# A change to a kernel

A Trainium2 kernel in raw Bass. Each change is traced through the code before it is run; then its result is given, and at the end why.

## The inputs

From the reference program:

~~~python
D_MODEL = 1024
BATCH = 1
SEQ = 256
DEPTH = 2
N_MIXERS = 2
N_GLA_LAYERS = (DEPTH + 1) // 2
N_DIFF_LAYERS = DEPTH // 2
RMS_EPS = 1e-6
GLA_HEADS = 4
GLA_DK = D_MODEL // 2 // GLA_HEADS
GLA_DV = D_MODEL // GLA_HEADS
GLA_GATE_RANK = 16
GLA_TAU = 16.0
GLA_CHUNK = 64
GLA_QK = GLA_HEADS * GLA_DK
GLA_V = GLA_HEADS * GLA_DV
GLA_IN = 2 * GLA_QK + 2 * GLA_V + GLA_GATE_RANK
DIFF_HEADS = D_MODEL // 128
DIFF_DH = 64
DIFF_DV = 2 * DIFF_DH
DIFF_QK = 2 * DIFF_HEADS * DIFF_DH
DIFF_VW = DIFF_HEADS * DIFF_DV
DIFF_IN = 2 * DIFF_QK + DIFF_VW
ROPE_DIMS = DIFF_DH // 4
ROPE_THETA = 500000.0
Q_BLOCK = 128
PEER_HEADS = 8
PEER_NKEYS = 128
PEER_N_EXPERTS = PEER_NKEYS * PEER_NKEYS
PEER_DKEY = 128
PEER_TOPK = 16
PEER_TOKEN_BLOCK = 128
kernel_name = "hybrid_gla_diffattn_peer"
_drawn_inputs = setup_inputs
def setup_inputs(seed: int = 0) -> dict:
    key = jax.random.key(seed)
    ks = jax.random.split(key, 24)
    f32 = jnp.float32
    D = D_MODEL
    def nrm(k, shape, scale):
        return jax.random.normal(k, shape, f32) * scale
    x = jax.random.normal(ks[0], (BATCH, SEQ, D), f32)
    positions = jnp.broadcast_to(jnp.arange(SEQ, dtype=jnp.int32)[None, :], (BATCH, SEQ))
    return {
        "x": x,
        "positions": positions,
        "norm_mix": 1.0 + nrm(ks[1], (DEPTH, D), 0.02),
        "norm_ffn": 1.0 + nrm(ks[2], (DEPTH, D), 0.02),
        "norm_final": 1.0 + nrm(ks[3], (D,), 0.02),
        "gla_w_in": nrm(ks[4], (N_GLA_LAYERS, D, GLA_IN), D ** -0.5),
        "gla_w_gate_up": nrm(ks[5], (N_GLA_LAYERS, GLA_GATE_RANK, GLA_QK), GLA_GATE_RANK ** -0.5),
        "gla_b_gate": nrm(ks[6], (N_GLA_LAYERS, GLA_QK), 0.1),
        "gla_norm": 1.0 + nrm(ks[7], (N_GLA_LAYERS, GLA_HEADS, GLA_DV), 0.02),
        "gla_w_out": nrm(ks[8], (N_GLA_LAYERS, GLA_V, D), GLA_V ** -0.5),
        "diff_w_in": nrm(ks[9], (N_DIFF_LAYERS, D, DIFF_IN), D ** -0.5),
        "diff_lambda_q1": nrm(ks[10], (N_DIFF_LAYERS, DIFF_DH), 0.1),
        "diff_lambda_k1": nrm(ks[11], (N_DIFF_LAYERS, DIFF_DH), 0.1),
        "diff_lambda_q2": nrm(ks[12], (N_DIFF_LAYERS, DIFF_DH), 0.1),
        "diff_lambda_k2": nrm(ks[13], (N_DIFF_LAYERS, DIFF_DH), 0.1),
        "diff_norm": 1.0 + nrm(ks[14], (N_DIFF_LAYERS, DIFF_HEADS, DIFF_DV), 0.02),
        "diff_w_out": nrm(ks[15], (N_DIFF_LAYERS, DIFF_VW, D), DIFF_VW ** -0.5),
        "peer_w_query": nrm(ks[16], (DEPTH, D, PEER_HEADS * 2 * PEER_DKEY), D ** -0.5),
        "peer_sub_keys": nrm(ks[17], (DEPTH, PEER_HEADS, 2, PEER_NKEYS, PEER_DKEY), PEER_DKEY ** -0.5),
        "peer_u": nrm(ks[18], (DEPTH, PEER_N_EXPERTS, D), D ** -0.5),
        "peer_v": nrm(ks[19], (DEPTH, PEER_N_EXPERTS, D), PEER_HEADS ** -0.5),
    }
def setup_inputs(seed=0):
    import zlib
    import numpy as np
    out = dict(_drawn_inputs(seed))
    spreads = {}
    factors = {'norm_final': 3.006, 'diff_lambda_q1': 6.422, 'diff_norm': 3.406}
    for name, (base, spread) in spreads.items():
        noise = np.random.default_rng([zlib.crc32(name.encode()), seed]).standard_normal(out[name].shape)
        drawn = base * np.exp(spread * noise) if base else spread * noise
        out[name] = __import__('jax').numpy.asarray(drawn.astype(out[name].dtype))
    for name, factor in factors.items():
        out[name] = (out[name] * factor).astype(out[name].dtype)
    return out
~~~

## The kernel

This version passes the check below. Parts that the changes do not touch are left out, as marked.

~~~python
import math
from contextlib import ExitStack
import numpy as np
import concourse.bass as bass
from concourse import mybir
P = 128
D = 1024
KD = D // P
SEQ = 256
NT = SEQ // P
EPS = 1e-6
NEG = -3.0e38
# ... lines 13 to 15 left out
DH, DDH, DDV = 8, 64, 128
ROPE, THETA = 16, 500000.0
PH, NK, TOPK = 8, 128, 16
HP = 2 * PH
SLOTS = PH * TOPK
PICKS = NT * SLOTS
NEXP = NK * NK
DIAGS = 8
LIST = 2 * TOPK
LISTS = SLOTS // LIST
TILES = 2 * NT
ROWS = TILES * SLOTS
FILL_NS = 1000
START = (0, 128, 256, 384)
BASE = (134, 262)
FINAL = 434
LANDED = 4
AHEAD = 7
TICKS = ROWS + LANDED + 4
IN_T, IN_STEP, TURN = 5, 0.65, 1.5
HEAD = 3
IN_END = [IN_T + KD * IN_STEP * (b + 1) + (TURN if b > 3 else 0) for b in range(6)]
ATT_T = IN_END[5] + TURN
NORM_O = ATT_T + (DH + 1) * HEAD + 1
OUT_T = NORM_O + 3
OUT_END = [OUT_T + 1 + KD * IN_STEP * (b + 1) for b in range(2)]
FFN_T = OUT_END[1] + 1
Q_T, Q_STEP = FFN_T + 4.5, 0.3
Q_END = [Q_T + 4 * KD * Q_STEP * (b + 1) for b in range(4)]
SEARCH_T, PAIR_T = Q_END[0] + 3, 16
SEARCH = [0, 17, 34, 52, 66, 84, 100, 112] + [t + SEARCH_T + PAIR_T * b for t in BASE for b in range(LISTS)]
SEARCH[10], SEARCH[11] = BASE[1] + 2, BASE[1] + IN_END[1] + 2
GATE_LAG, SETTLE_FIRST = 4, 5
FIVE_T = 11
ADD_T, HN2_T = (8, 13), 15
QUERY_T, QUERY_TICKS = {1: 11, 2: 20, 3: 28, 4: 42, 5: 57, 6: 74, 7: 90}, 14
TURN2_T = 24
UNITS = (("q", 0), ("q", 1), ("k", 0), ("k", 1), ("v", 0), ("v", 1), ("r", 0), ("r", 1), ("v", 2), ("out", 0),
         ("out", 1), ("v", 3), ("query", 0), ("scores", 0), ("r", 2), ("r", 3), ("out", 2), ("out", 3), ("query", 1), ("scores", 1), ("query", 2),
         ("query", 3), ("scores", 2), ("query", 4), ("scores", 3), ("query", 5), ("scores", 4),
         ("query", 6), ("scores", 5), ("query", 7), ("scores", 6), ("scores", 7))
def query_ticks(n):
# ... lines 58 to 73 stand in the diff
A_AT, A_ST, A_KN = (2560, 0), (3072, 512, 1536), 4096
A_QRY, A_SC = 2560, (3072, 3584, 0, 512)
A_HN, A_CAND, A_EQ = 26624, 28672, 29184
# ... lines 77 to 87 stand in the diff
        if n < len(FIRST):
            at = FIRST[n]
        elif n < SLOTS:
            at = EARLY[(n - len(FIRST)) % len(EARLY)]
        else:
            at = LATE[(n - SLOTS) % len(LATE)]
        home.append(at)
        turn.append(used.get(at, 0))
        before.append(last.get(at, -1))
        used[at], last[at] = used.get(at, 0) + 1, n
    return home, turn, before
# ... lines 99 to 104 stand in the diff
    return sum(k <= n for k in ADDED)
def trunk_kernel(nc, x, x_t, gains_t, positions, norm_ffn, norm_final,
                 gla_in, gla_low, gla_w_gate_up, gla_out,
                 diff_in, lq1, lk1, lq2, lk2, diff_out,
                 peer_query, peer_keys_t, peer_uv, out):
    f32, f32r, bf16 = mybir.dt.float32, mybir.dt.float32r, mybir.dt.bfloat16
    i32, u32 = mybir.dt.int32, mybir.dt.uint32
    ALU, ACT, AX = mybir.AluOpType, mybir.ActivationFunctionType, mybir.AxisListType
    ctx = ExitStack()
    with ctx:
        def sb(name, shape, dt=f32):
            return ctx.enter_context(nc.sbuf_tensor(name, shape, dt))
        sems = {}
        def S(name):
            if name not in sems:
                sems[name] = ctx.enter_context(nc.semaphore(name))
            return sems[name]
        arena = sb("arena", [P, 32768])
        h = sb("h", [P, NT, D])
        hnT = sb("hnT", [P, NT, KD, P])
        raw = sb("raw", [P, 4, D])
        ident = sb("ident", [P, P])
        iota = sb("iota", [P, TOPK])
        causalT = sb("causalT", [P, P])
        causal_add = sb("causal_add", [P, P])
        hrows = sb("hrows", [P, NT, D])
        gains = sb("gains", [P, 36])
        stat = sb("stat", [P, 64])
# ... lines 133 to 139 left out
        spare = sb("spare", [P, ROW])
# ... lines 141 to 143 left out
        def ar(off, n):
            return arena[:, off:off + n]
        def unit_bank(kind, n):
            return 4 + (UNITS.index((kind, n)) + 1) % 4
        G_MIX, G_GLA, G_DIFF, G_BG = 0, 16, 24, 32
        ST_SS, ST_V, ST_Y, ST_T, ST_DEC = 0, 8, 16, 24, 32
        words = hnT[:].rearrange("p m k t -> p (m k t)")
        dots, acts, weights, places = (words[:, k * PICKS:(k + 1) * PICKS] for k in range(4))
        diags = g_e3
# ... lines 153 to 158 left out
        def pair(n):
            at = HOME[n]
            if at in ("raw0", "raw1"):
                return raw[:].rearrange("p u d -> p (u d)")[:, int(at[3:]) * ROW:(int(at[3:]) + 1) * ROW]
            if at == "spare":
                return spare[:]
# ... lines 165 to 170 left out
            return pair(n)[:, D:ROW]
        def wait_landed(engine, n):
            engine.wait_ge(S(f"pair_loaded_{HOME[n]}"), 16 * (TURNS[n] + 1))
        g_z, g_t, g_cum, g_x = (raw[:, u, :] for u in range(4))
        g_e1, g_e4, g_e2 = g_z, g_t, g_x
        g_ones = hrows[:, 0, :]
        block = ctx.enter_context(nc.Block())
        @block.sync
        def _(sp):
            for m in range(NT):
                sp.dma_start(h[:, m, :], x[0, m * P:(m + 1) * P, :]).then_inc(S(f"x{m}_loaded"), 16)
            sp.dma_start(hnT[:].rearrange("p m k t -> p (m k t)"), x_t).then_inc(S("xt_loaded"), 16)
            for half, loaded in ((0, "win_top_loaded"), (1, "win_bottom_loaded")):
                c0 = half * WBLK // 2
                sp.dma_start(ar(c0, WBLK // 2), gla_in[0][:, c0:c0 + WBLK // 2]).then_inc(S(loaded), 16)
            for j, lq in enumerate((lq1, lk1, lq2, lk2)):
                sp.dma_start(rt[:, 256 + 64 * j:256 + 64 * j + DDH], lq.broadcast_to([P, DDH])
                             ).then_inc(S("lam_loaded"), 16)
            sp.wait_ge(S("gate_done"), 1)
            sp.dma_start(hrows[:, 1, :], norm_ffn[0].rearrange("(a n) -> a n", a=1).broadcast_to([P, D])
                         ).then_inc(S("gffn_loaded"), 16)
            sp.dma_start(ar(A_KEYT, HP * P), peer_keys_t[0]).then_inc(S("keys_loaded"), 16)
            for blk in range(4):
                sp.wait_ge(S(("v_done", "r_done")[blk // 2]), NT + blk % 2 + 1)
                sp.dma_start(ar(A_WQ + blk * WBLK, WBLK), peer_query[0, blk]).then_inc(S(f"wq_loaded{blk}"), 16)
            sp.wait_ge(S("scores_done"), 4 * NT)
            sp.dma_start(ar(A_KEYT1, HP * P), peer_keys_t[1]).then_inc(S("keys1_loaded"), 16)
            sp.dma_start(ar(A_GAIN, D), norm_ffn[1].rearrange("(a n) -> a n", a=1).broadcast_to([P, D])
# ... lines 199 to 212 stand in the diff
                load_halves(m, 16, peer_query[1], 4)
            sp.wait_ge(S("ffn1_rows"), NT)
            sp.dma_start(ar(A_GAIN, D), norm_final.rearrange("(a n) -> a n", a=1).broadcast_to([P, D])
                         ).then_inc(S("gfinal_loaded"), 16)
            sp.wait_ge(S("out_ready"), 1)
            sp.dma_start(out[0, 0:P, :], ar(A_FINAL, D)).then_inc(S("out_stored"), 16)
            sp.wait_ge(S("out_ready"), 2)
            sp.dma_start(out[0, P:2 * P, 0:512], ar(A_FINAL + D, 512)).then_inc(S("out_stored"), 16)
            sp.wait_ge(S("out_stored"), 16 * 2)
            sp.wait_ge(S("last_stored"), 16)
        @block.gpsimd
        def _(pool):
            pool.memset(ident[:], 0.0).then_inc(S("const0"), 1)
            pool.wait_ge(S("const0"), 1)
            pool.affine_select(out=ident[:], in_=ident[:], compare_op=ALU.not_equal, fill=1.0,
                               base=0, pattern=[[-1, P]], channel_multiplier=1
                               ).then_inc(S("ident_ready"), 1)
            pool.dma_start(w_glr[:].rearrange("p k n -> p (k n)"), gla_low).then_inc(S("glr_loaded"), 16)
            pool.wait_ge(S("xt_loaded"), 16)
            pool.wait_ge(S("small_loaded"), 16 * 2)
            for blk in range(1, 6):
                pool.dma_start(ar(blk * WBLK, WBLK), gla_in[blk]).then_inc(S(f"win_loaded{blk}"), 16)
            for blk in range(2):
                pool.dma_start(work[:, blk * WBLK:(blk + 1) * WBLK], gla_out[blk]).then_inc(S(f"wout_loaded{blk}"), 16)
            pool.memset(causalT[:], 1.0).then_inc(S("const0"), 1)
            pool.memset(causal_add[:], 0.0).then_inc(S("const0"), 1)
            pool.iota(iota[:], [[1, TOPK]], base=0, channel_multiplier=0,
# ... lines 240 to 250 left out
            for n in range(ROWS):
                if n == 0:
                    pool.wait_ge(S("first_listed"), 1)
                elif n == TOPK:
                    pool.wait_ge(S("listed"), 1)
                elif n % LIST == 0:
                    pool.wait_ge(S("listed"), n // LIST + 1)
                if n == FIRST.index(4096):
                    pool.wait_ge(S("kv_done"), 3)
                if n == len(FIRST) + EARLY.index("work0"):
                    pool.wait_ge(S("out_done"), 3)
                if n == len(FIRST) + EARLY.index("work2"):
# ... lines 263 to 265 left out
                if BEFORE[n] in ADDED:
                    pool.wait_ge(S("v_added"), added_to(BEFORE[n]))
                elif BEFORE[n] >= 0:
                    pool.wait_ge(S("v_used"), summed_to(BEFORE[n]))
                o = n % PICKS
# ... lines 271 to 275 left out
        def _(pe):
# ... lines 277 to 282 left out
            def unit(kind, n):
                u = UNITS.index((kind, n))
# ... lines 285 to 301 left out
            def turned_heads(kind, n, beside=None):
                blk = "qk".index(kind)
# ... lines 304 to 306 left out
                for j in range(2):
                    for k in range(KD):
                        if n == 0 and blk == 0 and j == 0 and k % 4 == 0:
                            pe.wait_ge(S("win_bottom_loaded" if k else "win_top_loaded"), 16)
                        w = ar(blk * WBLK + k * 512 + (2 * n + j) * P, P)
# ... lines 312 to 316 left out
            def rows(kind, n, beside={}):
                m, half = n // 2, n % 2
                dst = unit(kind, n)
                if kind == "out":
                    w = work[:, half * WBLK:(half + 1) * WBLK]
                    loaded = f"wout_loaded{half}"
                else:
                    blk = {"v": 2, "r": 4}[kind] + half
                    w = ar(blk * WBLK, WBLK)
# ... lines 326 to 337 left out
            def gla_scores():
                pe.wait_ge(S("klT_ready"), 1)
                for m in range(NT):
                    for hh in range(GH):
                        last = nc.tensor.transpose(bank(2 + m)[:, hh * P:(hh + 1) * P],
                                                   g_e4[:, hh * SEQ + m * P:hh * SEQ + (m + 1) * P], ident[:])
# ... lines 344 to 365 left out
            def gla_out(m):
# ... lines 367 to 382 left out
                last.then_inc(S("gla_o_done"), 1)
            def o_transposes(m):
                if m == 0:
                    pe.wait_ge(S("aT_ready"), NT)
                for k in range(KD):
# ... lines 388 to 390 left out
                    last = nc.tensor.transpose(bank_all[:, c:c + P], ar(A_R + m * D + k * P, P), ident[:])
                    if k % 4 == 3:
                        last.then_inc(S("o_transposed"), 1)
            def hn2_transposes(m):
                for k in range(KD):
                    if k % 4 == 0:
                        pe.wait_ge(S("hn2_ready"), 2 * m + k // 4 + 1)
                    last = nc.tensor.transpose(bank_all[:, 2 * BANK + k * P:2 * BANK + (k + 1) * P],
                                               hrows[:, m, k * P:(k + 1) * P], ident[:])
                    if k % 4 == 3:
                        last.then_inc(S("hn2_transposed"), 1)
            def query(m, b, beside=None):
# ... lines 403 to 406 left out
                for g in range(4):
                    for k in range(KD):
                        if n in QUERY_T:
                            at(QUERY_T[n] + query_ticks(n) * (KD * g + k + 1) / (4 * KD))
                        last = nc.tensor.matmul(dst[:, g * P:(g + 1) * P], ar(A_WQ + b * WBLK + k * 512 + g * P, P),
# ... lines 412 to 423 left out
                last.then_inc(S("scores_done"), 1)
            def expert_sum(n):
                tile = n // SLOTS
                if n % SLOTS == 0 and tile >= NT:
                    pe.wait_ge(S("h_updated"), 2 * (tile - NT + 1))
                if n == 0:
                    pe.wait_ge(S("states_ready"), 3)
                pe.wait_ge(S("diag_ready"), summed_to(n))
                wait_landed(pe, n)
                slot = (summed_to(n) - 1) % DIAGS
                for half in range(2):
                    last = nc.tensor.matmul(bank(2 * (tile % NT) + half),
                                            diags[:, slot * P:(slot + 1) * P],
                                            v_row(n)[:, half * 512:(half + 1) * 512],
                                            start=(n % SLOTS == 0), stop=(n % SLOTS == SLOTS - 1))
                    if n == ROWS - 1 and half == 0:
                        last.then_inc(S("half_summed"), 1)
                last.then_inc(S("v_used"), 1)
            summed = 0
            def at(t):
                nonlocal summed
                while summed < ROWS and SUM_T[summed] < int(t):
                    if summed not in ADDED:
                        expert_sum(summed)
                    summed += 1
            halves = 0
            def block1(t, dst):
                nonlocal halves
# ... lines 452 to 460 stand in the diff
                        halves += 1
            def turn(src, b, done):
                for k in range(KD):
                    last = nc.tensor.transpose(bank_all[:, b * BANK + k * P:b * BANK + (k + 1) * P],
                                               src[:, k * P:(k + 1) * P], ident[:])
                last.then_inc(S(done), 1)
            def diff(m, t):
                def scores(n):
                    hh = n % DH
                    if n % DH:
                        pe.wait_ge(S("s_evicted"), n)
                    for half in range(2):
                        r0 = half * DDH
                        last = nc.tensor.matmul(
                            bank(6 + half)[:, 0:(m + 1) * P],
                            x1(X_QT, hh * P, P)[r0:r0 + DDH, :],
                            arena[r0:r0 + DDH, A_KT + hh * SEQ:A_KT + hh * SEQ + (m + 1) * P],
                            start=True, stop=True)
                    last.then_inc(S("s_done"), 1)
                def attn_transposes(n):
                    pe.wait_ge(S("attn_ready"), n + 1)
                    if n >= 2:
                        pe.wait_ge(S("attnT_ready"), n - 1)
                    for kt in range(m + 1):
                        last = nc.tensor.transpose(bank(2 * m + n % 2)[:, kt * P:(kt + 1) * P],
                                                   x1(X_ATT, n % 2 * 256 + kt * P, P), ident[:])
                    last.then_inc(S("attn_transposed"), 1)
                def outputs(n):
# ... lines 489 to 496 left out
                first = m * DH
                for k in range(DH + 2):
                    at(t + HEAD * k)
                    if k < DH:
                        scores(first + k)
                    if k >= 2:
                        outputs(first + k - 2)
                    at(t + HEAD * k + 1)
                    if 1 <= k <= DH:
                        attn_transposes(first + k - 1)
            def layer1(m):
                t = BASE[m]
# ... lines 509 to 512 left out
                turn(x1(X_HX), 4, "mix_turned")
                at(t + IN_T)
                pe.wait_ge(S("mix_T"), m + 1)
                for b in range(6):
                    if b == 4:
                        at(t + IN_END[3])
                        pe.wait_ge(S("rope_ready"), 2 * m + 1)
                        turn(x1(X_Q), 6, "q_turned")
# ... lines 521 to 526 left out
                turn(x1(X_K), 6, "k_turned")
                at(t + ATT_T)
                pe.wait_ge(S("in1_evicted"), 6 * m + 6)
                pe.wait_ge(S("k_T"), m + 1)
                diff(m, t + ATT_T)
                at(t + OUT_T)
                pe.wait_ge(S("o1_rows"), m + 1)
                turn(x1(X_O), 6, "o1_turned")
                at(t + OUT_T + 1)
                pe.wait_ge(S("o1_T"), m + 1)
                for b in range(2):
                    block1(t + OUT_END[b] - KD * IN_STEP, bank(4 + b))
                at(t + FFN_T + 3)
                pe.wait_ge(S("ffn1_rows"), m + 1)
                turn(hrows[:, m, :], 6, "ffn1_turned")
                at(t + Q_T)
                pe.wait_ge(S("ffn1_T"), m + 1)
                for b in range(4):
                    query1(m, b, t + Q_END[b] - 4 * KD * Q_STEP)
                at(t + Q_END[3] + 1)
                scores1(m, 3)
            def scores1(m, b):
                pe.wait_ge(S("keys1_loaded"), 16)
                pe.wait_ge(S("qry1_evicted"), 4 * m + b + 1)
                for g in range(4 * b, 4 * b + 4):
                    last = nc.tensor.matmul(bank(4 + b)[:, g % 4 * P:(g % 4 + 1) * P], x1(X_QRY, g * P, P),
                                            ar(A_KEYT1 + g * P, P), start=True, stop=True)
                last.then_inc(S("scores1_done"), 1)
# ... lines 555 to 565 stand in the diff
                        scores1(m, b - 1)
                last.then_inc(S("half_used"), 2)
                halves += 2
            def first_query(half):
                pe.wait_ge(S("wq_loaded0"), 16)
                pe.wait_ge(S("hn2T_ready"), 2)
                dst = bank(unit_bank("query", 0))
                for g in (2 * half, 2 * half + 1):
                    for k in range(KD):
                        last = nc.tensor.matmul(dst[:, g * P:(g + 1) * P], ar(A_WQ + k * 512 + g * P, P),
                                                ar(A_HN + k * P, P), start=(k == 0), stop=(k == KD - 1))
                last.then_inc(S(("query0_half_done", "query_done")[half]), 1)
            def first_scores(half):
                pe.wait_ge(S(("query0_half_out", "query_out")[half]), 1)
                if half == 0:
                    pe.wait_ge(S("keys_loaded"), 16)
                dst = bank(unit_bank("scores", 0))
                for g in (2 * half, 2 * half + 1):
                    last = nc.tensor.matmul(dst[:, g * P:(g + 1) * P], ar(A_QRY + g * P, P),
                                            ar(A_KEYT + g * P, P), start=True, stop=True)
                last.then_inc(S(("scores0_half_done", "scores_done")[half]), 1)
            def first_head():
                hn2_transposes(0)
                unit("query", 0)
                first_query(0)
            def second_head():
                unit("scores", 0)
                first_scores(0)
# ... lines 594 to 632 left out
        def _(act):
            A = nc.scalar.activation
# ... lines 635 to 639 left out
            def root(n, width):
                act.wait_ge(S("mean_ready"), n)
                A(stat[:, ST_T:ST_T + width], stat[:, ST_V:ST_V + width], ACT.Sqrt).then_inc(S("root_ready"), 1)
            def hx_rows():
                act.preload_act_table(ACT.Sqrt)
                act.wait_ge(S("x0_loaded"), 16)
                A(raw[:, 0, :], h[:, 0, :], ACT.Square, accum_out=stat[:, ST_SS:ST_SS + 1]
# ... lines 647 to 649 left out
            def gate_low_out():
                act.wait_ge(S("gate_inner_done"), 1)
                A(gate_low, bank(4)[0:GRANK, 0:SEQ], ACT.Copy).then_inc(S("gate_low_ready"), 1)
            def unit_out(kind, n, dst, function=ACT.Copy, scale=1.0):
                act.wait_ge(S(f"{kind}_done"), n + 1)
                A(dst, bank(unit_bank(kind, n)), function, scale=scale).then_inc(S(f"{kind}_out"), 1)
            def q_out(n):
                unit_out("q", n, ar(A_Q + n * 512, 512), scale=GDK ** -0.5)
# ... lines 658 to 670 left out
            def first_query_out(half):
                act.wait_ge(S(("query0_half_done", "query_done")[half]), 1)
                A(ar(A_QRY + half * 256, 256), bank(unit_bank("query", 0))[:, half * 256:(half + 1) * 256], ACT.Copy
                  ).then_inc(S(("query0_half_out", "query_out")[half]), 1)
            def first_scores_out(half):
# ... lines 676 to 678 left out
                A(scores_of(0)[:, half * 256:(half + 1) * 256],
                  bank(unit_bank("scores", 0))[:, half * 256:(half + 1) * 256], ACT.Copy
                  ).then_inc(S(("scores0_half_out", "scores_out")[half]), 1)
            def gla_abs():
                act.wait_ge(S("z_ready"), 1)
                A(g_t, g_z, ACT.Abs).then_inc(S("act_chain"), 1)
            def gla_exp():
                act.wait_ge(S("act_chain"), 1)
                A(g_t, g_t, ACT.Exp, scale=-1.0).then_inc(S("act_chain"), 1)
            def gla_ln():
                act.wait_ge(S("act_chain"), 2)
                A(g_t, g_t, ACT.Ln, bias=1.0).then_inc(S("ln_ready"), 1)
            def gla_exps():
                act.wait_ge(S("x1_ready"), 1)
                A(g_e1, g_x, ACT.Exp, scale=1 / GTAU).then_inc(S("exps_ready"), 1)
                act.wait_ge(S("exps_ready"), 1)
                A(g_e2, g_x, ACT.Exp, scale=-1 / GTAU).then_inc(S("exps_ready"), 1)
                A(g_e3[:], g_cum, ACT.Exp, scale=1 / GTAU).then_inc(S("exps_ready"), 1)
                last_cum = g_cum.rearrange("p (g c) -> p g c", c=GCH)[:, :, GCH - 1]
                A(stat[:, ST_DEC:ST_DEC + GH * NCH], last_cum, ACT.Exp, scale=1 / GTAU).then_inc(S("exps_ready"), 1)
                act.wait_ge(S("x2_ready"), 1)
                A(g_e4, g_t, ACT.Exp, scale=1 / GTAU).then_inc(S("exps_ready"), 1)
            def gla_keys():
                act.wait_ge(S("kn_transposed"), 1)
                A(ar(A_KN, 1024), bank(2, 2), ACT.Copy).then_inc(S("kn_ready"), 1)
            def squared(m):
                return ar(A_HN + D, D) if m else raw[:, 0, :]
            def o_squares(m):
                act.wait_ge(S("gla_o_done"), m + 1)
                for hh in range(GH):
                    last = A(squared(m)[:, hh * GDV:(hh + 1) * GDV],
                             bank_all[:, 2 * BANK + hh * GDV:2 * BANK + (hh + 1) * GDV], ACT.Square,
                             accum_out=stat[:, ST_SS + hh:ST_SS + hh + 1])
                last.then_inc(S("o_squares"), 1)
            def o_root(m):
                act.preload_act_table(ACT.Sqrt)
                root(2 + 2 * m, GH)
            def o_turned(m, ks):
                for k in ks:
                    act.wait_ge(S("o_transposed"), 2 * m + k // 4 + 1)
                    c = 2 * m * BANK + k * P
                    A(hnT[:, m, k, :], bank_all[:, c:c + P], ACT.Copy,
                      scale=gains[:, G_GLA + k:G_GLA + k + 1]).then_inc(S(("oT_low", "oT_high")[k // 4]), 1)
            def squares2(m):
                act.wait_ge(S("out_out"), 2 * m + 2)
                A(squared(m), h[:, m, :], ACT.Square, accum_out=stat[:, ST_SS:ST_SS + 1]
                  ).then_inc(S("squares_summed"), 1)
                root(3 + 2 * m, 1)
            def hn2_turned(m, half):
                act.wait_ge(S("hn2_transposed"), 2 * m + half + 1)
                A(ar(A_HN + m * D + half * 512, 512), bank(2 + half), ACT.Copy).then_inc(S("hn2T_ready"), 1)
            def sincos():
                act.wait_ge(S("angles_ready"), 1)
                A(rt[:, 0:64], rt[:, 0:64], ACT.Sin).then_inc(S("sincos_ready"), 1)
            def lam_exps():
                act.wait_ge(S("lam_dots"), 1)
                A(stat[:, 50:52], stat[:, 48:50], ACT.Exp).then_inc(S("lam_exps"), 1)
            def gate_exps(n):
                act.wait_ge(S("gate_args"), n + 1)
                gg = ar(A_GG + n * LIST % PICKS, LIST)
# ... lines 739 to 774 stand in the diff
                A(dst, src, ACT.Copy, scale=scale).then_inc(S(done), 1)
            def gained1(turned, m, b, gain, done):
                act.wait_ge(S(turned), m + 1)
                for k in range(KD):
                    last = A(x1(X_T, k * P, P), bank_all[:, b * BANK + k * P:b * BANK + (k + 1) * P], ACT.Copy,
                             scale=gains[:, gain + k:gain + k + 1])
                last.then_inc(S(done), 1)
            def squares1(n, m):
                A(x1(X_HX), h[:, m, :], ACT.Square, accum_out=stat[:, ST_SS:ST_SS + 1]
                  ).then_inc(S("squares_summed"), 1)
                root(n, 1)
            def exps(n, m):
                w = (m + 1) * P
                act.wait_ge(S("max_ready"), n + 1)
                if n >= 2:
                    act.wait_ge(S("attn_ready"), n - 1)
                for half in range(2):
                    last = A(x1(X_P, n % 2 * 512 + half * 256, w), x1(X_S, n % 2 * 512 + half * 256, w), ACT.Exp,
                             bias=stat[:, 52 + (n % 2) * 2 + half:53 + (n % 2) * 2 + half],
                             accum_out=stat[:, 56 + (n % 2) * 2 + half:57 + (n % 2) * 2 + half])
                last.then_inc(S("exp_ready"), 1)
            def diff(m, t):
                w, first = (m + 1) * P, m * DH
                for k in range(DH + 1):
                    at(t + HEAD * k + 2)
                    if k < DH:
                        exps(first + k, m)
                    if k > 0:
                        n = first + k - 1
# ... lines 804 to 808 left out
                act.wait_ge(S("diff_o_done"), first + DH)
                for hh in range(DH):
                    last = A(x1(X_SQ, hh * DDV, DDV), bank_all[:, 4 * BANK + hh * DDV:4 * BANK + (hh + 1) * DDV],
# ... lines 812 to 814 left out
            def layer1(m):
                t = BASE[m]
                at(t)
                act.wait_ge(S("h_updated"), 2 * (m + 1))
                squares1(6 + 3 * m, m)
                at(t + 3)
                gained1("mix_turned", m, 4, G_MIX + KD, "mix_T")
                for b in range(6):
                    at(t + IN_END[b])
                    act.wait_ge(S("half_used"), 24 * m + 2 * (b + 1))
                    evicted(x1((X_Q, X_K)[b // 2], b % 2 * 512, 512) if b < 4 else ar(A_DV + m * D + b % 2 * 512, 512),
                            bank((6, 7, 4, 5, 4, 5)[b]), "in1_evicted", DDH ** -0.5 if b < 2 else 1.0)
                    if b == 4:
                        act.wait_ge(S("q_turned"), m + 1)
                        evicted(x1(X_QT), bank(6, 2), "q_T")
                act.wait_ge(S("k_turned"), m + 1)
                A(ar(A_KT, DH * SEQ).rearrange("p (h k) -> p h k", k=SEQ)[:, :, m * P:(m + 1) * P],
                  bank(6, 2).rearrange("p (h k) -> p h k", k=P), ACT.Copy).then_inc(S("k_T"), 1)
                diff(m, t + ATT_T)
                at(t + OUT_T)
                gained1("o1_turned", m, 6, G_DIFF, "o1_T")
                at(t + FFN_T)
                act.wait_ge(S("out1_added"), 2 * (m + 1))
                squares1(8 + 3 * m, m)
                at(t + FFN_T + 3)
                act.wait_ge(S("ffn1_turned"), m + 1)
                evicted(x1(X_T), bank(6, 2), "ffn1_T")
                for b in range(4):
                    at(t + Q_END[b])
                    act.wait_ge(S("half_used"), 24 * m + 16 + 2 * (b + 1))
                    evicted(x1(X_QRY, b * 512, 512), bank(4 + b), "qry1_evicted")
                    at(t + Q_END[b] + 2)
                    act.wait_ge(S("scores1_done"), 4 * m + b + 1)
                    evicted(x1(X_SC, b * 512, 512), bank(4 + b), "sc1_evicted")
            def rows_copied():
                act.wait_ge(S("ffn1_rows"), NT)
                act.wait_ge(S("sc1_evicted"), 4 * NT)
                A(bank(6, 2), hrows[:, NT - 1, :], ACT.Copy).then_inc(S("rows_copied"), 1)
            hx_rows()
            gate_low_out()
            sincos()
            gla_abs()
            gla_exp()
            lam_exps()
            q_out(0)
            gla_ln()
            q_out(1)
            gla_exps()
            k_out(0)
            k_out(1)
            v_out(0)
            gla_keys()
            v_out(1)
            act.preload_act_table(ACT.Silu)
            o_squares(0)
            r_out(0)
            o_root(0)
            act.preload_act_table(ACT.Silu)
            r_out(1)
            act.preload_act_table(ACT.Sqrt)
            o_turned(0, range(KD // 2))
            v_out(2)
            squares2(0)
# ... lines 878 to 914 left out
            act.preload_act_table(ACT.Gelu)
# ... lines 916 to 918 left out
            A(x1(X_HX, 0, 512), h[:, 1, 0:512], ACT.Square, accum_out=stat[:, ST_SS:ST_SS + 1]
# ... lines 920 to 924 left out
        def _(dve):
# ... lines 926 to 944 left out
            def hx_rows():
                link(V.memset(ar(A_HX + NT * P, P), 1.0))
                dve.wait_ge(S("x1_loaded"), 16)
                link(V.tensor_tensor_reduce(out=raw[:, 1, :], in0=h[:, 1, :], in1=h[:, 1, :], scale=1.0,
# ... lines 949 to 953 left out
                for m in range(NT):
                    V.tensor_scalar(ar(A_HX + m * P, P), ident[:], stat[:, ST_Y + m:ST_Y + m + 1], None, ALU.mult
# ... lines 956 to 1078 left out
            def lam_dots():
                dve.wait_ge(S("lam_loaded"), 64)
                for s in range(2):
                    link(V.tensor_tensor_reduce(out=rt[:, 512:576], in0=rt[:, 256 + 128 * s:320 + 128 * s],
                                                in1=rt[:, 320 + 128 * s:384 + 128 * s], scale=1.0, scalar=0.0,
# ... lines 1084 to 1101 left out
            def diff(m, t):
                w, first = (m + 1) * P, m * DH
# ... lines 1104 to 1118 left out
                def combined(n):
                    bf = n % 2
                    dve.wait_ge(S("exp_ready"), n + 1)
                    if n > first:
# ... lines 1123 to 1132 left out
                for k in range(DH + 1):
                    at(t + HEAD * k)
                    if k > 0:
                        combined(first + k - 1)
                    at(t + HEAD * k + 1)
                    if k < DH:
                        mask_and_max(first + k)
# ... lines 1140 to 1147 left out
            def mix_rows(m):
                t = BASE[m]
# ... lines 1150 to 1156 left out
            def turned(m, s):
                at(BASE[m] + IN_END[2 * s + 1] + 1)
                dve.wait_ge(S("in1_evicted"), 6 * m + 2 * s + 2)
                rope((X_Q, X_K)[s], m)
            def attended(m):
                t = BASE[m]
                diff(m, t + ATT_T)
                for b in range(2):
                    at(t + OUT_END[b])
                    dve.wait_ge(S("half_used"), 24 * m + 14 + 2 * b)
# ... lines 1167 to 1182 left out
            def dot(n):
                wait_landed(dve, n)
                o = n % PICKS
                normed = hrows[:, o // SLOTS, :]
                if n >= ROWS - SLOTS:
                    dve.wait_ge(S("rows_copied"), 1)
                    normed = bank(6, 2)
                V.tensor_tensor_reduce(out=u_row(n), in0=u_row(n), in1=normed, scale=1.0,
                                       scalar=0.0, op0=ALU.mult, op1=ALU.add, accum_out=dots[:, o:o + 1]
                                       ).then_inc(S("u_dotted"), 1)
            def added(n):
                if added_to(n) > 1:
                    dve.wait_ge(S("v_added"), added_to(n) - 1)
                dve.wait_ge(S("weighted"), n + 1)
                o = n % PICKS
                V.scalar_tensor_tensor(out=h[:, 0, :], in0=v_row(n), scalar=weights[:, o:o + 1], in1=h[:, 0, :],
                                       op0=ALU.mult, op1=ALU.add).then_inc(S("v_added"), 1)
            ticks = settled = 0
            def at(t):
                nonlocal ticks, settled
                while ticks < int(t):
                    if 0 <= ticks - LANDED < ROWS:
                        dot(ticks - LANDED)
                    if ticks == ADD_T[0]:
                        add_out(1, 0)
                    if ticks == ADD_T[1]:
                        add_out(1, 1)
                    if ticks == HN2_T:
                        hn2_rows(1)
                    for n in ADDED:
                        if SUM_T[n] == ticks:
                            added(n)
                    while settled < TILES * LISTS and max(needed_at(settled) + GATE_LAG, SETTLE_FIRST) <= ticks:
                        settle(settled)
                        settled += 1
                    ticks += 1
            def tops(off, half, b):
                return ar(off + b * 4 * TOPK, 4 * TOPK).rearrange("p (h q k) -> p h q k", h=2, q=2)[:, :, half, :]
            def search(tile, b):
                t = SEARCH[tile * LISTS + b]
                at(t)
                first = tile % NT * SLOTS + b * LIST
                spent = 0
                latest = START[tile] + b * LIST - AHEAD
# ... lines 1227 to 1230 left out
                def two_rounds(n, ns, src, top, idx):
                    for r in range(2):
                        for kind in range(3 if r == 0 else 2):
                            for j in range(n):
                                if kind == 0:
                                    last = V.max(top(j, r), src(j))
                                elif kind == 1:
# ... lines 1238 to 1260 left out
                bs, bp, gg = A_BS + b * LIST, A_BP + b * LIST, A_GG + first
# ... lines 1262 to 1264 left out
                b3 = ar(bs, LIST).rearrange("p (g k) -> p g k", k=TOPK)
                g3 = ar(gg, LIST).rearrange("p (g k) -> p g k", k=TOPK)
                V.tensor_tensor(g3, b3, b3[:, :, 0:1].broadcast_to([P, 2, TOPK]), ALU.subtract
                                ).then_inc(S("gate_args"), 1)
                pa, paf, ij = A_PA + b * 4 * TOPK, A_PAF + b * 2 * LIST, A_IJ + b * 2 * LIST
                pu = ar(bp, LIST).bitcast(u32)
                V.tensor_scalar(ar(pa, LIST).bitcast(u32), pu, 4, None, ALU.logical_shift_right)
                step(V.tensor_scalar(ar(pa + LIST, LIST).bitcast(u32), pu, 15, None, ALU.bitwise_and))
                used(600)
                ordered()
                step(V.tensor_copy(ar(paf, 2 * LIST), ar(pa, 2 * LIST).bitcast(u32)))
                e3 = e.rearrange("p (s k) -> p s k", k=TOPK)
                e4 = e.rearrange("p (h s k) -> p h s k", h=2, s=TOPK)
                for half in range(2):
                    ordered()
                    step(V.tensor_tensor(e3, ar(paf + half * LIST, LIST).unsqueeze(2).broadcast_to([P, LIST, TOPK]),
                                         iota[:].unsqueeze(1).broadcast_to([P, LIST, TOPK]), ALU.is_equal))
# ... lines 1282 to 1287 left out
                    step(V.tensor_reduce(ar(ij + half * LIST, LIST), e3, AX.X, ALU.add))
                    used(600)
                ordered()
                step(V.tensor_scalar(ar(ij, LIST), ar(ij, LIST), float(NK), float(tile // NT * NEXP), ALU.mult, ALU.add))
                ordered()
                V.tensor_tensor(places[:, first:first + LIST].bitcast(i32), ar(ij, LIST), ar(ij + LIST, LIST),
                                ALU.add).then_inc(S("listed"), 1)
            def first_search(j):
                sc, cand, e = scores_of(0), ar(A_CAND, 256), ar(A_EQ, 256)
                dve.wait_ge(S(("scores0_half_out", "scores_out")[j]), 1)
                def two_rounds(row, src, top, idx):
                    for r in range(2):
                        for kind in range(3 if r == 0 else 2):
                            for i in row:
# ... lines 1302 to 1304 left out
                                elif kind == 1:
# ... lines 1306 to 1320 left out
                last = V.tensor_tensor(ar(A_GG + c, TOPK), ar(bs, TOPK), ar(bs, 1).broadcast_to([P, TOPK]), ALU.subtract)
# ... lines 1322 to 1343 left out
            def settle(n):
                g3 = ar(A_GG + n * LIST % PICKS, LIST).rearrange("p (g k) -> p g k", k=TOPK)
# ... lines 1346 to 1351 left out
                V.tensor_tensor(g3, g3, ar(sm + 2, 2).unsqueeze(2).broadcast_to([P, 2, TOPK]), ALU.mult
                                ).then_inc(S("settled"), 1)
            def add_experts(tile):
                m = tile % NT
                dve.wait_ge(S("v_used"), summed_to((tile + 1) * SLOTS - 1))
                if tile == 0 and ADDED:
                    dve.wait_ge(S("v_added"), len(ADDED))
# ... lines 1359 to 1368 left out
            def final_rows():
                dve.wait_ge(S("half_summed"), 1)
                V.tensor_tensor(h[:, 1, 0:512], h[:, 1, 0:512], bank(2), ALU.add).then_inc(S("h_updated"), 1)
                dve.wait_ge(S("v_used"), summed_to(ROWS - 1))
                V.tensor_tensor(h[:, 1, 512:1024], h[:, 1, 512:1024], bank(3), ALU.add).then_inc(S("h_updated"), 1)
                dve.wait_ge(S("h_updated"), 8)
                link(V.tensor_tensor_reduce(out=x1(X_T, 0, 512), in0=h[:, 1, 512:1024], in1=h[:, 1, 512:1024], scale=1.0,
# ... lines 1376 to 1409 left out
            at(LANDED + 1)
# ... lines 1411 to 1442 left out
def kernel(**inputs):
# ... lines 1444 to 1449 left out
    def blocks(w):
        return w.reshape(KD, P, -1, 512).transpose(2, 1, 0, 3).reshape(-1, P, WBLK)
# ... lines 1452 to 1463 left out
    for name in _INS:
        a = _np.ascontiguousarray(inputs[name])
        arrays[f"in_{name}_dram"] = a
        args.append(nc.dram_tensor(f"in_{name}_dram", a.shape, _mybir.dt.from_np(a.dtype), kind="ExternalInput").ap())
    for i, (shape, dtype) in enumerate(_OUTS):
        dt = _mybir.dt.from_np(_np.dtype(dtype))
        args.append(nc.dram_tensor(f"out_{i}_dram", shape, dt, kind="ExternalOutput").ap())
# ... lines 1471 to 1473 left out
~~~

## The check

Each version is built for the chip and then run in the instruction-level simulator with its race detector on. The run must end, and the outputs must be finite and agree with the reference within bounds. A version can fail by a data race, a semaphore race, a deadlock, NaN or inf, wrong values, a read of memory that it has not written, or a refusal by the build. The simulator fills memory that was never written with NaN and refuses most reads of bytes that still belong to an earlier tile. The race detector takes semaphore waits and drains, with what follows from them, as order. Queue order serves between TensorE's matmuls and transposes, except in the row-tile case below; on another engine it does not order a compute instruction's write after an earlier compute instruction's read, whatever the distance. It also counts as data races, when nothing orders them, two engines on one PSUM bank and 32-partition quadrant, reads included; two matmuls from different row tiles of one tiling mode into one bank and quadrant; and two Pool instructions in which different Q7 cores both read or both write the same 16 partitions, the cores being counted from each operand's start partition. A wait on an engine's compute instruction covers its earlier compute instructions. Most reads of SBUF or PSUM bytes last written under another tensor's name are refused, padding included.

## Change 1, to the kernel above

~~~diff
--- before.py
+++ after.py
@@ -58,16 +58,8 @@
     return 4 if n <= 2 else QUERY_TICKS
 def needed_at(n):
     return START[n // LISTS] + n % LISTS * LIST
-def groups():
-    out, n = [], 0
-    while n < ROWS:
-        narrow = all(not b + ATT_T - 2 <= n + LANDED < b + NORM_O + 2 for b in BASE)
-        size = 1 if n >= ROWS - 2 else 2 if narrow or n % 4 else 4
-        out.append((n, size))
-        n += size
-    return out
-GROUPS = groups()
-SUM_T = [first + size + LANDED + j for first, size in GROUPS for j in range(size)]
+SUM_LAG = 2
+SUM_T = [n + LANDED + SUM_LAG for n in range(ROWS)]
 WBLK = KD * 512
 A_Q, A_K, A_V, A_R, A_HX, A_KEYT = 24576, 25600, 26624, 28672, 28672, 30720
 A_WQ = 8192
@@ -77,11 +69,14 @@
 A_TS, A_TI, A_TIF, A_BS, A_BP, A_PAF, A_IJ, A_SM, A_GG = 24576, 24832, 25088, 25344, 25472, 25600, 25856, 26112, 26128
 A_PA = A_TI
 A_HALF = (0, 2048, 16384, 18432)
+KEPT = {4: 14336, 8: 20480}
+HALVES = 24
+RING = [n for n in range(NT * HALVES) if n % HALVES not in KEPT]
 A_GAIN, A_DV, A_KT, A_KEYT1, A_FINAL = 22528, 26624, 28672, 30720, 30720
 ROW = 2 * D
 FIRST = ("spare", "raw0", "raw1", 6144, 4096)
 EARLY = ("work0", "work1", "spare", "raw0", "raw1", 6144, 4096, "work2", "work3")
-LATE = (8192, 10240, 12288, 14336, 20480, "spare", "raw0", "raw1", 6144, 4096)
+LATE = (8192, 10240, 12288, "spare", "raw0", "raw1", 6144, 4096)
 def homes():
     home, turn, before, last, used = [], [], [], {}, {}
     for n in range(ROWS):
@@ -99,6 +94,12 @@
 HOME, TURNS, BEFORE = homes()
 ADDED = [n for n in range(16, 80, 6)]
 SUMMED = [n for n in range(ROWS) if n not in ADDED]
+def half_at(n):
+    if n % HALVES in KEPT:
+        return KEPT[n % HALVES]
+    return A_HALF[RING.index(n) % 4]
+def half_turn(n):
+    return 0 if n % HALVES in KEPT else RING.index(n) // 4
 def summed_to(n):
     return sum(k <= n for k in SUMMED)
 def added_to(n):
@@ -199,14 +200,16 @@
                          ).then_inc(S("gffn1_loaded"), 16)
             def load_halves(m, first, w, blocks):
                 for j in range(2 * blocks):
-                    n = 24 * m + first + j
+                    n = HALVES * m + first + j
                     if n == 0:
                         sp.wait_ge(S("listed"), NT * LISTS)
-                    elif n > 3:
-                        sp.wait_ge(S("half_used"), n - 3)
+                    if n % HALVES in KEPT and m:
+                        continue
+                    if n in RING[4:]:
+                        sp.wait_ge(S("half_used"), RING[RING.index(n) - 4] + 1)
                     c0 = j % 2 * WBLK // 2
-                    sp.dma_start(ar(A_HALF[n % 4], WBLK // 2), w[j // 2][:, c0:c0 + WBLK // 2]
-                                 ).then_inc(S(f"half_loaded{n % 4}"), 16)
+                    sp.dma_start(ar(half_at(n), WBLK // 2), w[j // 2][:, c0:c0 + WBLK // 2]
+                                 ).then_inc(S(f"half_loaded_{half_at(n)}"), 16)
             for m in range(NT):
                 load_halves(m, 0, diff_in, 6)
                 load_halves(m, 12, diff_out, 2)
@@ -452,9 +455,9 @@
                 for k in range(KD):
                     at(t + IN_STEP * (k + 1))
                     if k % (KD // 2) == 0:
-                        pe.wait_ge(S(f"half_loaded{halves % 4}"), 16 * (halves // 4 + 1))
+                        pe.wait_ge(S(f"half_loaded_{half_at(halves)}"), 16 * (half_turn(halves) + 1))
                     last = nc.tensor.matmul(dst, x1(X_T, k * P, P),
-                                            ar(A_HALF[halves % 4] + k % (KD // 2) * 512, 512),
+                                            ar(half_at(halves) + k % (KD // 2) * 512, 512),
                                             start=(k == 0), stop=(k == KD - 1))
                     if k % (KD // 2) == KD // 2 - 1:
                         last.then_inc(S("half_used"), 1)
@@ -555,11 +558,11 @@
             def query1(m, b, t):
                 nonlocal halves
                 for j in range(2):
-                    pe.wait_ge(S(f"half_loaded{(halves + j) % 4}"), 16 * ((halves + j) // 4 + 1))
+                    pe.wait_ge(S(f"half_loaded_{half_at(halves + j)}"), 16 * (half_turn(halves + j) + 1))
                 for g in range(4):
                     for k in range(KD):
                         at(t + Q_STEP * (KD * g + k + 1))
-                        w = A_HALF[(halves + k // (KD // 2)) % 4] + k % (KD // 2) * 512 + g * P
+                        w = half_at(halves + k // (KD // 2)) + k % (KD // 2) * 512 + g * P
                         last = nc.tensor.matmul(bank(4 + b)[:, g * P:(g + 1) * P], ar(w, P), x1(X_T, k * P, P),
                                                 start=(k == 0), stop=(k == KD - 1))
                     if g == 0 and b:
@@ -739,36 +742,30 @@
                 A(gg, gg, ACT.Exp).then_inc(S("gate_exps"), 1)
                 act.preload_act_table(ACT.Gelu)
             ticks = acted = raised = 0
-            def expert_weights(g):
-                first, size = GROUPS[g]
-                o = first % PICKS
-                act.wait_ge(S("u_dotted"), first + size)
-                A(acts[:, o:o + size], dots[:, o:o + size], ACT.Gelu).then_inc(S("gelu_done"), 1)
-                act.wait_ge(S("settled"), first // LIST + 1)
-                act.wait_ge(S("gelu_done"), g + 1)
-                for n in range(first, first + size):
-                    o = n % PICKS
-                    A(weights[:, o:o + 1], acts[:, o:o + 1], ACT.Copy, scale=ar(A_GG + o, 1)
-                      ).then_inc(S("weighted"), 1)
-                for n in range(first, first + size):
-                    if n in ADDED:
-                        continue
-                    o, turn = n % PICKS, summed_to(n) - 1
-                    if n == 0:
-                        act.wait_ge(S("gla_o_done"), NT)
-                    if turn >= DIAGS:
-                        act.wait_ge(S("v_used"), turn - DIAGS + 1)
-                    act.wait_ge(S("weighted"), n + 1)
-                    A(diags[:, turn % DIAGS * P:(turn % DIAGS + 1) * P], ident[:], ACT.Copy, scale=weights[:, o:o + 1]
-                      ).then_inc(S("diag_ready"), 1)
+            def expert_weight(n):
+                o, turn = n % PICKS, summed_to(n) - 1
+                act.wait_ge(S("u_dotted"), n + 1)
+                A(acts[:, o:o + 1], dots[:, o:o + 1], ACT.Gelu).then_inc(S("gelu_done"), 1)
+                act.wait_ge(S("settled"), n // LIST + 1)
+                act.wait_ge(S("gelu_done"), n + 1)
+                A(weights[:, o:o + 1], acts[:, o:o + 1], ACT.Copy, scale=ar(A_GG + o, 1)).then_inc(S("weighted"), 1)
+                if n in ADDED:
+                    return
+                if n == 0:
+                    act.wait_ge(S("gla_o_done"), NT)
+                if turn >= DIAGS:
+                    act.wait_ge(S("v_used"), turn - DIAGS + 1)
+                act.wait_ge(S("weighted"), n + 1)
+                A(diags[:, turn % DIAGS * P:(turn % DIAGS + 1) * P], ident[:], ACT.Copy, scale=weights[:, o:o + 1]
+                  ).then_inc(S("diag_ready"), 1)
             def at(t):
                 nonlocal ticks, acted, raised
                 while ticks < int(t):
                     while raised < TILES * LISTS and needed_at(raised) <= ticks:
                         gate_exps(raised)
                         raised += 1
-                    while acted < len(GROUPS) and sum(GROUPS[acted]) - 1 + LANDED <= ticks:
-                        expert_weights(acted)
+                    while acted < ROWS and acted + LANDED <= ticks:
+                        expert_weight(acted)
                         acted += 1
                     ticks += 1
             def evicted(dst, src, done, scale=1.0):
~~~

### Trace

**1. Hunks in order.**
- Groups: `GROUPS` goes, and `SUM_T[n]` becomes n+6.
- Constants: `KEPT` gives halves 4 and 8 of each 24 the arena columns 14336 and 20480. `RING` holds the other 44 halves. `LATE` drops those two columns, going from 10 homes to 8.
- Helpers: `half_at` and `half_turn` are added.
- SP: the waits change, the loads of halves 28 and 32 are skipped, and semaphores are named by column.
- PE `block1` and `query1`: weight addresses and waits change.
- ACT: grouped weights become one row at a time, with `gelu_done` counted per row.

**2. Constants.** `SLOTS` is 8·16 = 128, `PICKS` 256, `ROWS` 512, `LISTS` 4 and `WBLK` 4096, so a half is 2048 columns. The kept areas are 14336..16384 and 20480..22528. `A_HALF` covers 0..4096 and 16384..20480, and `A_GAIN` starts at 22528. The remaining `LATE` columns are 8192..14336 and 4096..8192. None of these overlap.

**3. Ring numbers.** `RING` is 0,1,2,3,5,6,7,9,10,...; from index 7 on, within the first 24, RING[i] = i+2.
- n=5 has index 4, column 0, turn 1. SP waits `half_used` >= RING[0]+1 = 1, after half 0's matmuls.
- n=9 has index 7, column 18432, and waits for 4 (half 3).
- n=24 has index 22, column 16384, turn 5, and waits for RING[18]+1 = 21. `query1` adds 2 at its end, so the count passes from 20 to 22, and both halves are read by then.
- n=47 has index 43, and RING[39]=43 gives a wait for 44.

PE consumes halves in order and counts the kept ones too, so "half r used" is always count r+1. ACT's `24 * m + 2 * (b + 1)` stays right.

**4. Are the DMA counts on each column's semaphore exact?** PE waits `16 * (half_turn(halves) + 1)`. Half 5 waits 32 on `half_loaded_0`, where SP has posted halves 0 and 5. Each reload follows use of the previous contents, which PE read after the full count, so two loads never share the count in flight. That respects the Trainium skill's DMA page, where only the full 16 means landed. For halves 4, 8, 28 and 32 the turn is 0, and the single 16 satisfies both passes. `RING.index` is never asked for a kept half.

**5. Does half 28 hold half 4's weights?** `load_halves(m, 0, diff_in, 6)` takes `w[j // 2]` with the same j for both m, so the contents are equal. Does anything overwrite 14336 or 20480 between? `LATE` no longer names them, and `EARLY` and `FIRST` never did. Some layer-1 scratch offsets are left out. In the printed passing version, however, gathers used these columns from row 131 on, throughout both layer-1 passes, so scratch could not have shared them.

**6. Is the first load of half 4 or 8 ordered after the old contents?** These bytes were query blocks 1 and 3. n=4 has no `half_used` wait, but SP already passed `listed` >= 8 at n=0. The eighth list needs the last layer-0 scores, which need query 7 on PE. Ring column 16384, query block 2, is covered by the same wait. Thus `sp.wait_ge(S("listed"), NT * LISTS)` orders these loads, as SP's earlier `sp.wait_ge(S("scores_done"), 4 * NT)` already does.

**7. Eight gather homes.** EARLY's last rows are 124 spare, 125 raw0, 126 raw1 and 127 at 6144. Now 128..130 take 8192, 10240 and 12288; 131 takes spare (before = 124), 132 raw0, 134 6144 (127) and 135 4096 (119). Row 136 waits for row 128. `homes()` recomputes `TURNS` and `BEFORE`, and Pool waits `v_used` or `v_added` from them.

Can that starve the dots? Row n's dot stands at DVE tick n+4. Its load needs the sum of n-8 at PE tick n-2; at 131 it needs 124's sum at tick 130 against a dot at 135. No cycle results. Pool lines 263 to 265 are left out; whether they index `LATE` cannot be seen.

**8. ACT row order.** Row n waits `u_dotted` n+1, then Gelu, then `settled` n//32+1, `gelu_done` n+1, the weight, `weighted` n+1, and the diagonal. For an added row (16, 22, ...) it returns after the weight, and DVE's `added` waits `weighted`. Slot reuse waits `v_used` turn-7, so all eight matmul reads precede the rewrite. In layer 1 `acts` and `weights` columns recur 256 rows later, and intervening `weighted` and `v_used` waits order them. Operands are [128,1] SBUF columns, legal for ACT.

**9. Do earlier ACT ticks create a deadlock?** Row 0 now acts at tick 4 while `SETTLE_FIRST` is 5. ACT therefore blocks until DVE runs tick 5, whose dot needs row 1's load. The settle needs `gate_exps(0)`, done at ACT tick 0. The ACT schedule around there is left out, so this is not fully closed.

At row 32, settle stands at DVE tick 36 and ACT row 32 at tick 36; settle needs only `gate_exps` from ACT tick 32.

In attention with t = 134+39.2 = 173.2, ACT at 175.2+3k emits ticks to 174+3k and needs DVE's dot there. DVE emits it in its `at(176.2+3k)`, after `mask_and_max(k)` and before `combined(k)`, which is what waits for `exp_ready`. ACT then waits `max_ready`, already issued. PE at 174.2+3k emits sums to tick 173+3k, row 167+3k, whose ACT tick 171+3k comes before `exps(k-1)`. Order holds.

**10. Layer-1 edges.** At `FFN_T` (82.6) ACT runs to tick 215 for m=0 and 343 for m=1, rows 211 and 339. Old groups ended on those same odd rows, so the demand on DVE is old. At `t + 3`, tick 136 is new (row 132), but `in1_evicted`, which ACT produces later, DVE first wants after `at(150)`.

**11. Ends.** Row 511 has its sum at tick 517 and ACT at 515, below `TICKS` = 520. Row 127 sums at 133, before BASE 134, and row 255 at 261, before 262, as in the old pair groups. Tile bank use at those edges is thus unmoved. Semaphore names balance: two half columns gained, two pair columns lost.

**12. Weighing.** No printed fault was found. The riskiest new access is half 28's read of 14336 from a load made one pass earlier; it closes by `LATE` no longer naming the column and by the `half_loaded_14336` wait. What remains is a build stop or stall through unseen schedule lines. The forecast is a pass.

Verdict before the run: it passes the check (chance of passing: 82 in 100).

### Result

The version deadlocked.

~~~text
DeadlockException: Deadlock detected!
simulate(): machine quiescent with 13 timeline(s) still parked — deadlock:
  Core 0: ACT waits for DVE, DVE waits for ACT.
  Core 0: ACT is stuck at I-9135 (Activation, kernel.py:748): u_dotted (Sem236) is 384 and must be >= 385. DVE I-13677 (ISA, kernel.py:1187) would add 1, but comes 1 instruction after I-12615, where DVE is stuck; 127 more instructions would add to it.
  Core 0: DVE is stuck at I-12615 (CustomDveAnt, kernel.py:1187): rows_copied (Sem245) is 0 and must be >= 1. ACT I-9146 (Activation, kernel.py:849) would add 1, but comes 7 instructions after I-9135, where ACT is stuck.
  Core 0: PE is stuck at I-5150 (EventSemaphore, just before kernel.py:438): diag_rea
~~~

## Trying a fix

The message's ACT line holds row 384's Gelu, wanting `u_dotted` >= 385; its DVE line holds `dot(384)`, which, as 384 = `ROWS - SLOTS`, wants `rows_copied`, still 0. `rows_copied()` comes later in ACT's own program. In `layer1(1)` the last `at(t + Q_END[b] + 2)` is `at(389.5)`, so it runs tick 388. The change's test `acted + LANDED <= ticks` admits row 384 there, since 384 + 4 = 388. The old pair (384, 385) needed tick 389, after the copy. As long as `dot(384)` waits for the copy, a repair must keep row 384 behind `rows_copied()`, which itself needs the last scores evicted. Ending the last block's `at` one tick earlier supplies that, matches PE's `at(t + Q_END[3] + 1)`, and keeps weights row by row. Other score evictions end by tick 378 and reach no row near 384.

~~~diff
--- before.py
+++ after.py
@@ -841,5 +841,5 @@
                     act.wait_ge(S("half_used"), 24 * m + 16 + 2 * (b + 1))
                     evicted(x1(X_QRY, b * 512, 512), bank(4 + b), "qry1_evicted")
-                    at(t + Q_END[b] + 2)
+                    at(t + Q_END[b] + (2 if b < 3 else 1))
                     act.wait_ge(S("scores1_done"), 4 * m + b + 1)
                     evicted(x1(X_SC, b * 512, 512), bank(4 + b), "sc1_evicted")
~~~

`at(388.5)` stops after tick 387, so ACT has issued rows through 383, all of whose dots precede DVE's wait. PE's last `scores1` follows sums only through row 381. ACT can therefore evict, copy and release `dot(384)`. For m=0, ACT reaches row 255 and PE needs 253. No count or address changes. What remains is a fault in the last 128 rows or a race that the deadlock hid. Chance of passing: 85 in 100.

The patched version passed the check.

The run confirms that the cycle at row 384 is gone and that it hid no second fault in the simulator; the patched version was not run on a chip. It cures the fault. The call of `rows_copied()` stands in left-out lines, so its place after the last score eviction, with no row 384 between, rests on the message, which puts it 7 instructions after row 384's Gelu, and on the passing run. Given up is row 384's weight ahead of the last score eviction. Since the edit tests `b` alone, block 3 of m=0 also moves row 256 behind its eviction, which the deadlock did not ask for. Row-by-row weights stay.

## Why change 1 failed

The deciding rule is the code's emission order with ACT's in-order queue: an instruction may not wait for anything that depends on a later instruction of the same engine. The Trainium skill's TensorE page makes the ScalarE and VectorE queues strict FIFO, so a chip would hang too (not run). Before the change, `GROUPS` protected this spot: with groups of two, an even last tick admitted no new row.

The trace in hindsight. Step 10 failed. It checked `FFN_T` and `t + 3`, and recognised that an even last tick now emits one extra row ("tick 136 is new (row 132)"). It never carried this to the `at` calls before the query and score evictions, where b=3, m=1 ends on an even tick.

Step 11 went on to rows 511, 127 and 255; row 384, where `if n >= ROWS - SLOTS` adds a wait on ACT's own `rows_copied`, was visited by no step. That condition, the `act.wait_ge(S("sc1_evicted"), 4 * NT)` inside `rows_copied` and the `at` before the last eviction are all printed and show the cycle.

Step 9 examined ACT/DVE order at the start, at row 32 and in attention only. Step 12's "No printed fault was found" is therefore wrong. Step 8 also miscounts, without bearing on this failure: the wait for turn-7 covers the slot's previous user, turn-8, whose reads are two matmuls, and not "all eight matmul reads". The half and semaphore counts in steps 3 and 4 hold, and the patched version leaves them as they are.

To carry over. When a change makes one engine emit rows earlier in a static tick schedule, compute the last row emitted at every `at` on that engine. Check any row whose producer waits on something the same engine emits after that `at`.
